# A change to a kernel

A Trainium2 kernel in Tile. Each change is traced through the code before it is run; then its result is given, and at the end why.

## The inputs

From the reference program:

~~~python
D_MODEL = 1024
BATCH = 1
SEQ = 256
DEPTH = 1
N_MIXERS = 4
EPS = 1e-6
CONV_WIDTH = 31
HGRN_EXPAND = 128
HGRN_HEADS = D_MODEL // HGRN_EXPAND
HGRN_CHUNK = 64
POOL_WINDOWS = (2, 4, 8, 16)
POOL_GROUPS = len(POOL_WINDOWS)
POOL_DIM = D_MODEL // POOL_GROUPS
SB_HEADS = 16
SB_HEAD_DIM = D_MODEL // SB_HEADS
SB_BLOCK = 128
MOE_GROUPS = 4
MOE_EXPERTS_PER_GROUP = 8
MOE_EXPERTS = MOE_GROUPS * MOE_EXPERTS_PER_GROUP
MOE_TOP_K = 2
MOE_HIDDEN = D_MODEL // 2
MOE_BLOCK = 128
DEPTH_2 = 2
N_A = DEPTH_2 // 2
N_B = DEPTH_2 - N_A
H_A = 16
NOPE_A = 64
ROPE_A = 32
V_A = 64
Q_LORA = 768
KV_LORA = 256
WIDTH_A = H_A * V_A
QBLOCK = 128
H_B = 16
HD_B = 64
WIDTH_B = H_B * HD_B
MOBA_BLOCK = 256
MOBA_TOPK = 3
QCHUNK = 8
THETA = 10000.0
LN_EPS = 1e-5
RMS_EPS = 1e-6
ALPHA = (2 * DEPTH_2) ** 0.25
BETA = (8 * DEPTH_2) ** (-0.25)
_drawn_inputs = setup_inputs
def setup_inputs(seed=0):
    out = dict(first_inputs(seed))
    for name, value in second_inputs(seed + 1).items():
        if name != "x":
            out[name + "_2"] = value
    return out
def setup_inputs(seed=0):
    import zlib
    import numpy as np
    out = dict(_drawn_inputs(seed))
    spreads = {}
    factors = {'ada_b': 3.007,
     'norm_mix_g': 5.403,
     'conv_b_in': 8.0,
     'conv_b_dw': 7.356,
     'conv_ln_g': 4.909,
     'conv_ln_b': 6.692,
     'moe_b_rg': 8.0,
     'moe_b_re': 8.0,
     'mla_q_norm_2': 8.0,
     'mla_kv_norm_2': 8.0}
    for name, (base, spread) in spreads.items():
        noise = np.random.default_rng([zlib.crc32(name.encode()), seed]).standard_normal(out[name].shape)
        drawn = base * np.exp(spread * noise) if base else spread * noise
        out[name] = __import__('jax').numpy.asarray(drawn.astype(out[name].dtype))
    for name, factor in factors.items():
        out[name] = (out[name] * factor).astype(out[name].dtype)
    return out
~~~

## The kernel

This version passes the check below. Parts that the changes do not touch are left out, as marked.

~~~python
from contextlib import ExitStack
import concourse.bass as bass
import concourse.tile as tile
from concourse import mybir
F32 = mybir.dt.float32
F32R = mybir.dt.float32r
I32 = mybir.dt.int32
AF = mybir.ActivationFunctionType
OP = mybir.AluOpType
AX = mybir.AxisListType
P = 128
T = 256
NT = 2
D = 1024
KD = 8
E = 32
FH = 512
CAP = 64
TAPS = 31
PADL = 31
UW = PADL + T
VW = 284
EPS = 1e-6
NH = 16
QL = 768
KVL = 256
RD = 32
ALPHA = 4.0 ** 0.25
LN_EPS = 1e-5
BIG = 1.0e30
V_C, V_AB, V_MIX, V_FFN, V_BIN, V_BDW, V_LNG, V_LNB, V_QN, V_KN, V_FIN = 0, 8, 56, 64, 72, 88, 96, 104, 112, 118, 120
V_ROWS = 128
W_LG, W_LB = 0, 8
# ... lines 34 to 36 left out
CONV_PE = (4, 5, 6, 7)
VV_N = (1, 2)
VV_ACT = [(n, b) for n in VV_N for b in range(4)]
WSP = 4
LN_DVE = tuple(range(8))
HALVED = (3,)
ADA_AT = (2, 8, 8, 8)
CONV = ((0,), (4,), (1,), (5,), (6,), (2, 3), (7,))
PRE = 2
LAST_CUT = 4
RING_A = 3
RING_B = 3
RING_D_AT = 2
RING_D = 2
OVF_AT = 20
TC_ACT = (1,3,5,7)
SPLIT_AHEAD = 2
TC_FIRST = 3
TC_TAGS = ("pt", "pt", "sc2", "sc3")
KR_ACT = 1
KN_ACT = (1, 3)
ROT_Q = ("pj","sc3")
ROT_KV = ("pj", "sc0", "sc3", "sc1")
ROT_Q0 = ("pj", "pj")
ROT_OUT = ("pj", "pj", "sc0", "sc1")
ROT_B = ("pj", "pj", "sc0", "sc1")
QC_ACT = (0,1)
SPLIT_FIRST = 2
SPLIT_EARLY = 2
GATE_A = ()
GATE_B = (0, 1)
OUT_A = 4, 1
OUT_B = 4, 2
WARM = 3
SPLIT_WAIT = 2
FIN_ACT = ((0, 1), (1, 0))
CQ_FIRST = 2
def pieces():
    out = []
    def add(shape, *key):
        out.append((key, shape))
    def add_ada(v):
        for h in range(2):
            add((KD, 512), "ada", v * D + h * 512)
# ... lines 81 to 90 left out
    def add_moe(e, part):
        add(((KD, FH), (KD, FH), (4, D))[part], "moe", e, part)
# ... lines 93 to 115 left out
PIECES, WO_AT, MOE_FROM, MOE_TO = pieces()
class Weights:
    def __init__(self, nc, pools, ahead):
        self.nc, self.pools, self.ahead = nc, pools, ahead
        self.src, self.tiles, self.nload, self.nget, self.cap = [], [], 0, 0, 1 << 30
        self.named, self.cuts = {}, {}
    def add(self, ap, shape, pool=None):
        if pool is None:
            pool = self.pools.pop(0)
            self.pools.append(pool)
        self.src.append((ap, shape, pool))
    def fill(self, upto):
        while self.nload < min(upto, self.cap, len(self.src)):
# ... lines 129 to 132 left out
            t = self.named.get(pool, pool).tile([P, 4096], F32, name="w", tag="w")
# ... lines 134 to 143 left out
    def peek(self, n):
        self.fill(self.nget + n + 1)
        return self.tiles[self.nget + n]
    def get(self):
        i = self.nget
        self.fill(i + 1 + self.ahead)
        self.nget += 1
        t = self.tiles[i]
        self.tiles[i] = None
        return t
def build(tc, A, out, dbg=None, stop=None):
# ... lines 155 to 157 left out
    PSUM = bass.MemoryType.PSUM
    def dump(name, t):
        if name in dbg:
            nc.sync.dma_start(dbg[name], t)
    def mm(o, l, r, start, stop):
        ins = nc.tensor.matmul(o, l, r, start=start, stop=stop)
        if pe_order:
            tc.keep_in_program_order(ins)
        return ins
    def tr(o, i):
        ins = nc.tensor.transpose(o, i, ident)
        if pe_order:
            tc.keep_in_program_order(ins)
    pe_order = []
    const = ctx.enter_context(tc.tile_pool(name="const", bufs=1))
    ring_a = ctx.enter_context(tc.tile_pool(name="ring_a", bufs=RING_A))
    ctxR, ctxE = ExitStack(), ExitStack()
    ring_b = ctxR.enter_context(tc.tile_pool(name="ring_b", bufs=RING_B))
# ... lines 176 to 183 left out
    W = Weights(nc, order, 2 * (RING_A + RING_B))
    flat, at = A["wst"], 0
# ... lines 186 to 204 left out
    rt = ctxR.enter_context(tc.tile_pool(name="rt", bufs=1))
    ctxH = ExitStack()
    hx = ctxH.enter_context(tc.tile_pool(name="hx", bufs=1, side="right"))
    pre = ctxB.enter_context(tc.tile_pool(name="pre", bufs=1))
    cst = const.tile([P, C_SEL], F32, name="cst")
    cstp = pre.tile([P, C_N - C_SEL], F32, name="cstp")
    vec = const.tile([P, V_ROWS], F32, name="vec")
    x2 = const.tile([P, NT, D], F32, name="x2")
    vraw = pre.tile([P, P], F32, name="vraw")
# ... lines 214 to 218 left out
    ident = cst[:, C_ID:C_ID + P]
    slot64 = cst[:, C_SLOT:C_SLOT + CAP]
    sel, tri, id4, i32 = (cstp[:, c - C_SEL:c - C_SEL + n] for c, n in ((C_SEL, P), (C_TRI, P), (C_ID4, 32), (C_I32, 32)))
    ones = pre.tile([P, P], F32, name="ones")
    nc.vector.memset(ones, 1.0)
    mean1 = pre.tile([P, P], F32, name="mean1")
    nc.vector.memset(mean1, 1.0 / D)
    crep = pre.tile([P, KD, 32], F32, name="crep")
    modc = const.tile([P, 48], F32, name="modc")
    zeros = pre.tile([P, 74], F32, name="zeros")
    nc.vector.memset(zeros, 0.0)
    aff = const.tile([P, 4, KD], F32, name="aff")
    small = const.tile([P, 16], F32, name="small")
    expn = const.tile([P, 8], F32, name="expn")
    nc.gpsimd.memset(expn, -0.5)
    def rsqrt(dst, ss, scale, eps):
        n = dst.shape[-1]
        nc.vector.tensor_scalar(dst, ss, scale, eps, op0=OP.mult, op1=OP.add)
        return nc.gpsimd.tensor_tensor(out=dst, in0=dst, in1=expn[:, :n], op=OP.pow)
    def split(hi, lo, src, eng=None):
        a = nc.scalar.copy(hi, src)
        return a, (eng or nc.vector).tensor_sub(lo, src, hi.bitcast(F32))
    def scaled_split(hi, lo, src, g):
        a = nc.scalar.activation(hi, src, AF.Identity, scale=g)
        return a, nc.vector.scalar_tensor_tensor(lo, src, g, hi.bitcast(F32), op0=OP.mult, op1=OP.subtract)
    def ada_part(psp, pool, ps=None):
        w = W.get()
        pt = psp.tile([P, 512], F32, name="adp", tag="adp")
        for k in range(KD):
            j = k % 4
            mm(pt[32 * j:32 * j + 32, :], crep[:, k, :], w[:, k, :], k < 4, k >= 4)
        if ps is None:
            ps = pool.tile([P, 512], F32, name="ads", tag="ads")
        nc.scalar.copy(ps, pt)
        return ps
    def ada_cols(v, psp, pool):
        for h in range(2):
            ps = ada_part(psp, pool)
            pc = psp.tile([P, 4, 4, 32], F32, name="adc", tag="adc")
            for q in range(4):
                nc.tensor.transpose(pc[:, q].rearrange("p j r -> p (j r)"), ps[:, P * q:P * q + P], ident)
            c = slice(8 * v + 4 * h, 8 * v + 4 * h + 4)
            nc.vector.reduce_sum(modc[:, c], pc[:, :, :, 0], axis=AX.X)
            nc.vector.tensor_add(modc[:, c], modc[:, c], vec[:, V_AB + 8 * v + 4 * h:V_AB + 8 * v + 4 * h + 4])
    def ada_row(v, h, ps, psp):
        pr = psp.tile([P, 512], F32, name="adr", tag="adr")
        mm(pr, sel, ps, True, False)
        for q in range(4):
            r = V_AB + 8 * v + 4 * h + q
            mm(pr[:, P * q:P * q + P], ident[:, r:r + 1].to_broadcast([P, P]), vraw, False, q == 3)
        nc.scalar.copy(ps, pr)
    wk = ctxB.enter_context(tc.tile_pool(name="wk", bufs=2))
    ctxP = ExitStack()
    xy = ctxP.enter_context(tc.tile_pool(name="xy", bufs=1))
    ctxV = ExitStack()
    cv = ctxV.enter_context(tc.tile_pool(name="cv", bufs=1))
    ctxS = ExitStack()
    wsp = ctxS.enter_context(tc.tile_pool(name="wsp", bufs=WSP))
    psA = ctxB.enter_context(tc.tile_pool(name="psA", bufs=1, space=PSUM))
    psU = ctxB.enter_context(tc.tile_pool(name="psU", bufs=2, space=PSUM))
    wr = pre.tile([P, KD, 36], F32, name="wr")
    br = pre.tile([P, 36], F32, name="br")
    wdw = pre.tile([P, KD, TAPS], F32, name="wdw")
    wcol = pre.tile([P, 256], F32, name="wcol")
    pv = psU.tile([P, P], F32, name="pv", tag="tp")
# ... lines 284 to 294 left out
    sq = xy.tile([P, D], F32, name="sq", tag="up")
    st = pre.tile([P, 8], F32, name="st")
# ... lines 297 to 299 left out
    xn = xy.tile([P, NT, D], F32, name="xn", tag="y")
    for t in range(NT):
        nc.vector.tensor_scalar(xn[:, t, :], x2[:, t, :], st[:, 2 + t:3 + t], None, op0=OP.mult)
    def transpose_k(src, k):
        pt = psU.tile([P, T], F32, name="pt", tag="tp")
        for t in range(NT):
            nc.tensor.transpose(pt[:, P * t:P * t + P], src[:, t, P * k:P * k + P], ident)
        return pt
    ada_cols(1, psA, wk)
    xT = xy.tile([P, KD, T], F32, name="xT", tag="up")
# ... lines 310 to 315 left out
    def halves(w, c0):
        ws = []
        for i in range(2):
            wh = wsp.tile([P, 4, P], F32R, name="wh", tag="wh")
            wl = wsp.tile([P, 4, P], F32R, name="wl", tag="wl")
            split(wh, wl, w[:, 4 * i:4 * i + 4, c0:c0 + P])
            ws.append((wh, wl))
        return ws
    first = halves(W.peek(2), 0)
    ada_cols(0, psA, wk)
    hh = hx.tile([P, KD, T], F32R, name="hh")
    hl = hx.tile([P, KD, T], F32R, name="hl")
# ... lines 328 to 332 left out
    y = xy.tile([P, KD, T], F32, name="y", tag="y")
    def uproj(w, c0, ws=None):
        ws = ws or halves(w, c0)
        pu = psU.tile([P, T], F32, name="pu", tag="pu")
        n = 0
        for k in range(KD):
            wh, wl = ws[k // 4]
            for l, r in ((wh, hh), (wh, hl), (wl, hh)):
                mm(pu, l[:, k % 4, :], r[:, k, :], n == 0, n == 23)
                n += 1
        return pu
    def conv_taps(ms):
        for k in range(TAPS):
            for m in ms:
                u = up[:, m, k + 1:k + 1 + T]
                if k == 0:
                    nc.vector.tensor_scalar(y[:, m, :], u, wdw[:, m, 0:1], vec[:, V_BDW + m:V_BDW + m + 1],
                                            op0=OP.mult, op1=OP.add)
                else:
                    nc.vector.scalar_tensor_tensor(y[:, m, :], u, wdw[:, m, k:k + 1], y[:, m, :],
                                                   op0=OP.mult, op1=OP.add)
    def conv_pe(m, n):
        py = psU.tile([P, T], F32, name="py", tag="pu") if n else psA.tile([P, T], F32, name="py", tag="adr")
        cvp = (cv, cv2)[n % 2]
        vs, ws = [], []
        for b in range(4):
            bb = 4 * m + b
            vv = cvp.tile([P, VW], F32, name="vv", tag=f"vv{b}")
# ... lines 361 to 363 left out
            else:
                pvv = psU.tile([P, VW], F32, name="pvv", tag="tp")
# ... lines 366 to 369 left out
            wb = cvp.tile([P, 8, 32], F32, name="wb", tag=f"wb{b}")
# ... lines 371 to 379 left out
    for q in range(4):
        w = W.get()
        for i in range(2):
# ... lines 383 to 385 left out
            if up is None:
                up = xy.tile([P, KD, UW], F32, name="up", tag="up")
                nc.gpsimd.memset(up[:, :, 0:PADL], 0.0)
            sg = wk.tile([P, T], F32, name="sg", tag="sg")
# ... lines 390 to 396 left out
    cv2 = ctxV.enter_context(tc.tile_pool(name="cv2", bufs=1))
    ring_c = ctxE.enter_context(tc.tile_pool(name="ring_c", bufs=1, side="right"))
# ... lines 399 to 401 left out
    mp = wk.tile([P, T], F32, name="mp", tag="mp", bufs=1)
    CONV_ORDER = [k for g in CONV for k in g]
    asum = wk.tile([P, T], F32, name="asum", tag="asum", bufs=1)
    ssum = wk.tile([P, T], F32, name="ssum", tag="ssum", bufs=1)
    def running_sum(i, acc, new, first):
        if i == first + 1:
            nc.gpsimd.tensor_add(acc, y[:, CONV_ORDER[first], :], new)
        elif i > first:
            nc.gpsimd.tensor_add(acc, acc, new)
    def products(col, src, stop):
        for t in range(NT):
            mm(pst[:, col + t:col + t + 1], src[:, P * t:P * t + P], mean1[:, 0:1], False, stop and t == NT - 1)
    def chunk_stats(i, k):
        nc.vector.tensor_sub(y[:, k, :], y[:, k, :], mp)
        if i < 6:
            s2 = ssum if i == 0 else wk.tile([P, T], F32, name="s2", tag="sg")
# ... lines 418 to 426 left out
        elif i > 5:
            s2 = wk.tile([P, T], F32, name="s2", tag="sg")
# ... lines 429 to 432 left out
    g2b = rt.tile([P, D], F32, name="g2b")
    def ada_at(i):
# ... lines 435 to 438 left out
        if i == ADA_AT[1]:
            ada_cols(3, psA, wk)
            sw = pre.tile([P, KD, 36], F32, name="sw")
            s36 = pre.tile([P, 36], F32, name="s36")
            nc.vector.tensor_tensor(out=sw, in0=wr, in1=modc[:, 24:32].unsqueeze(2).to_broadcast([P, KD, 36]), op=OP.mult)
            nc.vector.reduce_sum(s36, sw.rearrange("p k n -> p n k"), axis=AX.X)
            pc36 = psA.tile([P, 36], F32, name="pc36", tag="adc")
# ... lines 446 to 454 left out
    for group in CONV:
        if group[0] in CONV_PE:
# ... lines 457 to 459 left out
        for k in group:
            if i < PRE:
                running_sum(i, asum, y[:, k, :], 0)
            if i == PRE - 1:
                pmp = psA.tile([P, T], F32, name="pmp", tag="pmu")
# ... lines 465 to 467 left out
                pms = psA.tile([P, T], F32, name="pms", tag="pmu")
                pst = psA.tile([P, 4], F32, name="pst", tag="adr")
# ... lines 470 to 479 left out
    wsp = ctxP.enter_context(tc.tile_pool(name="wsp", bufs=WSP))
# ... lines 481 to 487 left out
    rst = wk.tile([P, T], F32, name="rst", tag="mp", bufs=1)
    for t in range(NT):
        nc.vector.tensor_scalar(rst[:, P * t:P * t + P], ident, st[:, t:t + 1], None, op0=OP.mult)
    prs = psA.tile([P, T], F32, name="prs", tag="adr")
# ... lines 492 to 494 left out
    yh = xy.tile([P, KD, T], F32R, name="yh", tag="up")
    xt = ctxP.enter_context(tc.tile_pool(name="xt", bufs=1))
    yl = xt.tile([P, KD, T], F32R, name="yl")
    for k in range(KD):
        nc.vector.tensor_mul(y[:, k, :], y[:, k, :], prs)
        ys = wk.tile([P, T], F32, name="ysl", tag="ht")
# ... lines 501 to 509 left out
    pl = psA.tile([P, 74], F32, name="pl", tag="pmu")
    mm(pl, ones, zeros, True, False)
    def wout(ms, wss):
        parts = []
        for m, ws in zip(ms, wss):
            parts.append((ws, psU.tile([P, T], F32, name="po", tag="pu")))
        for k in range(KD):
            for ws, po in parts:
                wh, wl = ws[k // 4]
                mm(po, wh[:, k % 4, :], yh[:, k, :], k == 0, False)
                mm(po, wh[:, k % 4, :], yl[:, k, :], False, False)
                mm(po, wl[:, k % 4, :], yh[:, k, :], False, k == KD - 1)
        return [q[1] for q in parts]
    def before(m):
        nc.scalar.copy(x2T[:, m, :], transpose_k(x2, m))
    def residual(m, po):
        nc.vector.scalar_tensor_tensor(x2T[:, m, :], po, modc[:, 16 + m:17 + m], x2T[:, m, :], op0=OP.mult, op1=OP.add)
    def after(m):
        s2 = qsum if m == 0 else wk.tile([P, T], F32, name="s2", tag="sg")
# ... lines 529 to 537 left out
        pt = psU.tile([P, NT, P], F32, name="pt", tag="tp")
# ... lines 539 to 541 left out
    qsum = wk.tile([P, T], F32, name="qsum", tag="ssum", bufs=1)
# ... lines 543 to 560 left out
    after(KD - 1)
    dump("x2", x2)
    del yh, yl, y, x2T
    ctxP.close()
    ring_d = ctxE.enter_context(tc.tile_pool(name="ring_d", bufs=RING_D, side="right"))
# ... lines 566 to 568 left out
    rsqrt(st[:, 6:8], pl[:, 72:74], 1.0 / D, EPS)
    nc.scalar.activation(expn[:, 4:5], st[:, 6:7], AF.Exp, scale=0.0)
    rs2 = rt.tile([P, NT], F32, name="rs2")
    nc.vector.tensor_copy(rs2, st[:, 6:8])
    lg = pre.tile([P, NT, 36], F32, name="lg")
    for t in range(NT):
        nc.vector.scalar_tensor_tensor(lg[:, t, :], pl[:, 36 * t:36 * t + 36], st[:, 6 + t:7 + t], br, op0=OP.mult, op1=OP.add)
    dump("lg", lg)
    posp = rt.tile([P, NT, E], F32, name="posp")
    G = rt.tile([P, NT, E], F32, name="G")
    r1 = pre.tile([P, NT, 16], F32, name="r1")
# ... lines 580 to 582 left out
    g4 = pre.tile(B4, F32, name="g4")
    eq4 = pre.tile(B4, F32, name="eq4")
    em = pre.tile(B32, F32, name="em")
    t32 = pre.tile(B32, F32, name="t32")
    oh1 = pre.tile(B32, F32, name="oh1")
    oh2 = pre.tile(B32, F32, name="oh2")
    def first_max(val, n, mx, oh, tmp):
        b = [P, NT, n]
        nc.vector.reduce_max(mx, val, axis=AX.X)
        nc.vector.tensor_tensor(out=tmp, in0=val, in1=mx.to_broadcast(b), op=OP.is_lt)
        nc.vector.scalar_tensor_tensor(tmp, tmp, 64.0, i32[:, 0:n].unsqueeze(1).to_broadcast(b),
                                       op0=OP.mult, op1=OP.add)
        nc.vector.tensor_reduce(out=r1[:, :, 15:16], in_=tmp, op=OP.min, axis=AX.X)
        nc.vector.tensor_tensor(out=oh, in0=tmp, in1=r1[:, :, 15:16].to_broadcast(b), op=OP.is_equal)
# ... lines 597 to 617 left out
    pp = psA.tile([P, NT, E], F32, name="pp", tag="adc")
# ... lines 619 to 621 left out
    nc.vector.scalar_tensor_tensor(posp, pp, 1.0, oh1, op0=OP.add, op1=OP.mult)
# ... lines 623 to 627 left out
    ring_f = ctxE.enter_context(tc.tile_pool(name="ring_f", bufs=1, side="right"))
# ... lines 629 to 637 left out
    mo = ctxC.enter_context(tc.tile_pool(name="mo", bufs=1))
    pacc = ctxC.enter_context(tc.tile_pool(name="pacc", bufs=1, space=PSUM))
    pme = ctxC.enter_context(tc.tile_pool(name="pme", bufs=2, space=PSUM))
    acc = [[pacc.tile([P, 512], F32, name=f"acc{t}{j}") for j in range(2)] for t in range(NT)]
    def one_hots(n, pcol, slots):
        oh = mo.tile([P, NT, n, CAP], F32, name="oh")
        for t in range(NT):
            for i in range(n):
                nc.vector.tensor_scalar(oh[:, t, i], slots, pcol(i, t), rs2[:, t:t + 1], op0=OP.is_equal, op1=OP.mult)
        return oh
    def gather(oh, xg, ks, w, pg=None):
        if pg is None:
            pg = pme.tile([P, 512], F32, name="pg", tag="x")
        for i, k in enumerate(ks):
            for t in range(NT):
                mm(pg[:, P * i:P * i + w], x2[:, t, P * k:P * k + P], oh[:, t].rearrange("p e s -> p (e s)"), t == 0, t == 1)
        for i, k in enumerate(ks):
            pk = pg[:, P * i:P * i + w]
            if k % 2:
                nc.vector.tensor_scalar(xg[:, k, :w], pk, aff[:, 1, k:k + 1], modc[:, 24 + k:25 + k],
                                        op0=OP.mult, op1=OP.add)
            else:
                nc.scalar.activation(xg[:, k, :w], pk, AF.Identity, scale=aff[:, 1, k:k + 1],
                                     bias=modc[:, 24 + k:25 + k])
    ig = mo.tile([P, NT, P + 2 * E], F32R, name="ig")
    for t in range(NT):
        nc.scalar.copy(ig[:, t, 0:P], ident)
    nc.scalar.copy(ig[:, :, P:P + E], G)
    nc.vector.tensor_sub(ig[:, :, P + E:], G, ig[:, :, P:P + E].bitcast(F32))
    def scatter_matrix(e, between):
        oh = mo.tile([P, NT, 3, CAP], F32R, name="ohs")
        for t in range(NT):
            for i in range(3):
                nc.vector.tensor_scalar(oh[:, t, i], slot64, posp[:, t, e + i % 2:e + i % 2 + 1], None, op0=OP.is_equal)
        se = mo.tile([P, 2, T], F32R, name="se")
        gs = mo.tile([P, 2, 2], F32, name="gs", tag="gs", bufs=2)
        for i in range(2):
            pt = pme.tile([P, NT, P + 2 * E], F32, name="pt2", tag="x")
            for t in range(NT):
                mm(pt[:, t, :], oh[:, t, i:i + 2].rearrange("p e s -> p (e s)"), ig[:, t, :], True, True)
            nc.scalar.copy(se[:, i, :].rearrange("p (t q) -> p t q", t=NT), pt[:, :, 0:P])
            nc.vector.tensor_reduce(out=gs[:, i, :],
                                    in_=pt[:, :, P:].rearrange("p t (h e) -> p e t h", h=2)[:, e:e + 2],
                                    op=OP.add, axis=AX.XY)
            del pt
            if i == 0:
                between()
        return se, gs
    def gated_scatter_matrix(pc, gc, slots):
        pt = pme.tile([P, T], F32, name="pt3", tag="x")
        for t in range(NT):
            go = mo.tile([P, 2, CAP], F32, name="go", tag="hid")
            for i in range(2):
                nc.vector.tensor_scalar(go[:, i], slots, pc[:, t:t + 1], gc[:, t:t + 1], op0=OP.is_equal, op1=OP.mult)
            tr(pt[:, P * t:P * t + P], go.rearrange("p e s -> p (e s)"))
            del go
        se = mo.tile([P, T], F32, name="sef", tag="se")
        nc.scalar.copy(se, pt)
        return se
    def proj_in(pgu, i, xs, w, k0=0, n=KD):
        for k in range(k0, k0 + n):
            for j in range(2):
                mm(pgu[64 * j:64 * j + 64, 256 * i:256 * i + 256], xs(k), w[:, k - k0, 256 * j:256 * j + 256],
                   k == 0, k == KD - 1)
    def hidden(pgu):
        hid = mo.tile([P, 256], F32, name="hid", tag="hid")
        nc.scalar.activation(hid, pgu[:, 0:256], AF.Silu)
        nc.vector.tensor_mul(hid, pgu[:, 256:512], hid)
        return hid
    def hidden_t(hid):
        pt = pme.tile([P, 256], F32, name="pth", tag="x")
        for q in range(2):
            tr(pt[:, P * q:P * q + P], hid[:, P * q:P * q + P])
        hT = mo.tile([P, 2, 2, CAP], F32, name="hTe", tag="hTe")
        nc.vector.tensor_copy(hT, pt.rearrange("p (q j s) -> p q j s", q=2, j=2))
        return hT
    def proj_out(hT, swap, w, between=None):
        pys = pme.tile([P, 512], F32, name="pys", tag="x")
        for c in range(4):
            j, q = c // 2, c % 2
            if c == 2 and between is not None:
                between()
            for i in range(2):
                o = 512 * (i ^ swap)
                mm(pys[64 * i:64 * i + 64, :], hT[:, q, j, :], w(c, o), c == 0, c == 3)
        return pys
    def overflow():
        with tc.For_i(0, E, 1) as e:
            pc = mo.tile([P, NT], F32, name="pc", tag="pc")
            gc = mo.tile([P, NT], F32, name="gc", tag="gc")
            for t in range(NT):
                nc.vector.tensor_copy(pc[:, t:t + 1], posp[:, t, bass.ds(e, 1)])
                nc.vector.tensor_copy(gc[:, t:t + 1], G[:, t, bass.ds(e, 1)])
            def part(n, k, c=0):
                wt = mo.tile([P, 512], F32, name="wo", tag="yh1")
                q = (D * k + c) if n == 2 else 512 * k
                nc.gpsimd.dma_start(wt, A["moe"][bass.ds(e, 1), n, :, q:q + 512].rearrange("o p n -> p (o n)"))
                return wt
            so = mo.tile([P, CAP], F32, name="so", tag="so")
            xg = mo.tile([P, KD, P], F32, name="xg", tag="xg", bufs=2)
            for r in range(1, T // CAP):
                nc.vector.tensor_scalar(so, slot64, float(CAP * r), None, op0=OP.add)
                oh = one_hots(1, lambda i, t: pc[:, t:t + 1], so)
                for q in range(2):
                    gather(oh, xg, range(4 * q, 4 * q + 4), CAP)
                se = gated_scatter_matrix(pc, gc, so)
                pgu = pme.tile([P, 512], F32, name="pgu", tag="x")
                for i, n in enumerate((0, 1)):
                    for k in range(KD):
                        proj_in(pgu, i, lambda k: xg[:, k, 0:CAP], part(n, k).unsqueeze(1), k, 1)
                hid = hidden(pgu)
                del pgu
                pys = proj_out(hidden_t(hid), 0, lambda c, o: part(2, c, o))
                ys = mo.tile([P, 512], F32, name="yse", tag="yh0")
                for j in range(2):
                    nc.vector.tensor_mul(ys[64 * j:64 * j + 64, :], pys[64 * j:64 * j + 64, :],
                                         g2b[64 * j:64 * j + 64, 512 * j:512 * j + 512])
                del pys, hid
                for t in range(NT):
                    for j in range(2):
                        mm(acc[t][j], se[64 * j:64 * j + 64, P * t:P * t + P], ys[64 * j:64 * j + 64, :], False, False)
                del se, ys
    def scatter(item, t, first, last, js=(1, 0)):
        for j in js:
            for q in range(2):
                ins = mm(acc[t][j], item[0][:, j, P * t:P * t + P], item[1][j][q], first and q == 0, last and q == 1)
        return ins
    def start(e, xg, i, pgu, w, half=None):
        k0, n = (0, KD) if half is None else (KD // 2 * half, KD // 2)
        proj_in(pgu, i, lambda k: xg[:, k, CAP * (e % 2):CAP * (e % 2) + CAP], w[:, k0:k0 + n], k0, n)
    def group(e):
        return (one_hots(2, lambda i, t: posp[:, t, e + i:e + i + 1], slot64),
                mo.tile([P, KD, P], F32, name="xg", tag="xg", bufs=2))
    def most_slots(mxi):
        mx = mo.tile([P, 2], F32, name="mx")
        nc.vector.reduce_max(mx[:, 0:1], posp.rearrange("p t e -> p (t e)"), axis=AX.X)
        pm = pme.tile([1, P], F32, name="pm", tag="x")
        nc.tensor.transpose(pm, mx[:, 0:1], ident)
        nc.vector.reduce_max(mx[0:1, 1:2], pm, axis=AX.X)
        nc.vector.tensor_copy(mxi, mx[0:1, 1:2])
    mxi = rt.tile([1, 1], I32, name="mxi")
    nxt = group(0)
    for q in range(4):
        gather(*nxt, range(2 * q, 2 * q + 2), P, acc[q // 2][q % 2])
    done = hid = hn = None
    def ahead():
        nonlocal hn
        hn = hidden_t(hid)
    def put():
        for t in range(NT):
            scatter(done, t, e < 4, False)
    for e in range(E):
        if e % 2 == 0:
            xg = nxt[1]
            nxt = None
        if e == OVF_AT:
            put()
        if e == OVF_AT:
            W.cap = 1 << 30
            rv = nc.values_load(mxi[0:1, 0:1], min_val=0, max_val=T)
            with tc.If(rv > CAP):
                overflow()
            for t in range(NT):
                for j in range(2):
                    mm(acc[t][j], ident, x2[:, t, 512 * j:512 * j + 512], False, False)
        if e % 2 == 0 and e + 2 < E:
            nxt = group(e + 2)
        if e == 0:
            pgu = pme.tile([P, 512], F32, name="pgu", tag="pgu")
# ... lines 807 to 809 left out
        if hn is None:
            hid = hidden(pgu)
            pgu = None
        if e + 1 < E:
            if e % 2:
                xg = nxt[1]
            pgu = pme.tile([P, 512], F32, name="pgu", tag="pgu")
            start(e + 1, xg, 0, pgu, W.get())
        hT = hidden_t(hid) if hn is None else hn
        hid = hn = None
        if e == 1:
            most_slots(mxi)
        wu = W.get() if e + 1 < E else None
        if e % 2 == 0:
            if e != OVF_AT and e:
                put()
            if nxt is not None:
                for q in range(2):
                    gather(*nxt, range(4 * q, 4 * q + 4), P)
            se, gs = scatter_matrix(e, lambda: start(e + 1, xg, 1, pgu, wu, 0))
            start(e + 1, xg, 1, pgu, wu, 1)
            y = [[mo.tile([P, 512], F32R, name=f"y{q}{j}", tag=f"y{q}{j}") for q in "hl"] for j in range(2)]
        elif wu is not None:
            start(e + 1, xg, 1, pgu, wu)
        del wu
        w = W.get()
        if e == E - 2:
            hid = hidden(pgu)
        pys = proj_out(hT, e % 2, lambda c, o: w[:, c, o:o + 512], ahead if e == E - 2 else None)
        hT = w = None
        yt = mo.tile([P, 512], F32, name="yt")
        for i in range(2):
            j = i ^ (e % 2)
            r = slice(64 * i, 64 * i + 64)
            nc.vector.scalar_tensor_tensor(yt[r, :], pys[r, :], gs[r, j, e % 2:e % 2 + 1], g2b[r, 512 * j:512 * j + 512],
                                           op0=OP.mult, op1=OP.mult)
            split(y[j][0][r, :], y[j][1][r, :], yt[r, :])
        del pys, yt
        if e % 2:
            done = (se, y)
            del se, y, gs
    pe_order.clear()
    ctxE.close()
    ctxD = ExitStack()
    sp = ctxD.enter_context(tc.tile_pool(name="sp", bufs=4, side="right"))
    class Splits:
        def __init__(self):
            self.plan, self.ready, self.held, self.n = [], [], {}, 0
            self.after = ()
        def add(self, piece, view, shape):
            self.plan.append((piece, view, shape))
        def make(self):
# ... lines 862 to 874 left out
            h = sp.tile([P, 1024], F32R, name="sh", tag="sh")[:, :m].rearrange(pat, **kw)
            l = sp.tile([P, 1024], F32R, name="sl", tag="sl")[:, :m].rearrange(pat, **kw)
# ... lines 877 to 881 left out
        def get(self):
            while self.n < len(self.plan) and len(self.ready) <= SPLIT_AHEAD:
                self.make()
            return self.ready.pop(0)
    S = Splits()
    def plan_chunks(piece, cs, k=KD):
        for c in cs:
            S.add(piece, lambda w, c=c: w[:, :, P * c:P * c + P], (k, P))
    def plan_rows(piece, n):
        for k0 in range(0, KD, 2):
            S.add(piece, lambda w, k0=k0: w[:, k0:k0 + 2, :], (2, n))
    def plan_kv(c, s_):
        S.add("ukv", lambda w: w.rearrange("p k (h s d) -> p k h s d", s=2, d=64)[:, :, 8 * c:8 * c + 8, s_, :],
              (2, 8, 64))
    def plan_q(i):
        for c in (2, 0, 1):
            S.add(f"uq{i}", lambda w, c=c: (w.rearrange("p k (h d) -> p k h d", d=96)[:, :, :, 64:96] if c == 2 else
                                            w.rearrange("p k (h d) -> p k h d", d=96)[:, :, 2 * c:2 * c + 2, 0:64]),
                  (6, 4, 32) if c == 2 else (6, 2, 64))
# ... lines 901 to 929 left out
    pw = pme.tile([P, 512], F32, name="pw", tag="pgu")
    for i in range(WARM):
        with tc.issue_after(last.ins):
            last = mm(pw, ident, g2b[:, 0:512], True, True)
    del done, xg, pw
    junk = mo.tile([P, KD, P], F32, name="junk", tag="xg", bufs=2)[:, 0:4].rearrange("p a b -> p (a b)")
    sts = const.tile([P, 16], F32, name="sts")
# ... lines 937 to 950 left out
    S.after = (a, v)[:SPLIT_WAIT]
# ... lines 952 to 957 left out
        S.ready, S.held = [], {}
# ... lines 959 to 961 left out
    tl = ctxD.enter_context(tc.tile_pool(name="tl", bufs=1))
    t8 = ctxD.enter_context(tc.tile_pool(name="t8", bufs=7))
    tw = ctxD.enter_context(tc.tile_pool(name="tw", bufs=2))
    ps = ctxD.enter_context(tc.tile_pool(name="ps", bufs=1, space=PSUM))
    tbl = tl.tile([P, T_N], F32, name="tbl")
    nc.scalar.dma_start(tbl, A["tbl"])
    one1 = tl.tile([P, 1], F32, name="one1")
    nc.vector.memset(one1, 1.0)
    v2 = tl.tile([P, 32], F32, name="v2")
    v2r = tl.tile([32, P], F32, name="v2r")
    nc.scalar.dma_start(v2r, A["vecs2"])
    def tab(a, n=T):
        return tbl[:, a:a + n]
    def rows(*aps):
        t = big("rows", shape=(2, D))
        for i, ap in enumerate(aps):
            nc.scalar.dma_start(t[:, i, :], ap.to_broadcast([P, D]))
        return t
    def big(name, dt=F32, shape=(KD, T)):
        return t8.tile([P, *shape], dt, name=name, tag="t8")
    def to_channels(ts, src, g_col, b_col, hi, lo):
        c = slice(P * ts[0], P * ts[-1] + P)
        n = P * len(ts)
        for k in range(KD):
            tag = TC_TAGS[k % len(TC_TAGS)]
            pt = ps.tile([P, n], F32, name="pt", tag=tag, bufs=2 if tag == "pt" else 1)
# ... lines 988 to 993 left out
            xf = tw.tile([P, n], F32, name="xf", tag="xf")
# ... lines 995 to 1003 left out
    def accumulator(n):
        tag = rotation.pop(0)
        rotation.append(tag)
        return ps.tile([P, n], F32, name="pj", tag=tag, bufs=2 if tag == "pj" else 1)
    def proj_t(wh, wl, kk, xh, xl):
        po = accumulator(T)
        for k in range(kk):
            mm(po, wh(k), xh[:, k, :], k == 0, False)
            mm(po, wh(k), xl[:, k, :], False, False)
            mm_last[:] = mm(po, wl(k), xh[:, k, :], False, k == kk - 1),
        return po
    mm_last = []
    def chunk_t(kk, xh, xl, pat=None):
        wh, wl = S.get()
        if pat is not None:
            wh, wl = wh.rearrange(pat), wl.rearrange(pat)
        return proj_t(lambda k: wh[:, k], lambda k: wl[:, k], kk, xh, xl)
    def proj_tok(n, xh, xl, held=2, cut=1):
        pieces = [(0, accumulator(n), slice(0, n))]
        for i in range(cut):
            pieces.append((1, accumulator(n // cut), slice(n // cut * i, n // cut * (i + 1))))
        def part(t, po, cols, k0, wh, wl):
            c = slice(P * t, P * t + P)
            for k in range(2):
                q = k0 + k
                mm(po, xh[:, q, c], wh[:, k, cols], q == 0, False)
                mm(po, xl[:, q, c], wh[:, k, cols], False, False)
                mm(po, xh[:, q, c], wl[:, k, cols], False, q == KD - 1)
# ... lines 1032 to 1042 left out
    def rope_end():
        dst, raw, rh, rl, rot, cos, sin = ropes.pop(0)
        pr = ps.tile([P, T], F32, name="pr", tag="pt", bufs=2)
# ... lines 1046 to 1051 left out
        t1 = tw.tile([P, T], F32, name="t1", tag="xf")
# ... lines 1053 to 1058 left out
    def rope_flush():
        while ropes:
            rope_end()
    spare = [0, 1, 2]
    def rope_t(dst, pin, rot, cos, sin):
        raw = tw.tile([P, T], F32, name="raw", tag="raw")
        nc.scalar.copy(raw, pin)
        rh = rl = None
        if rot.dtype == F32R:
            spare.append(spare.pop(0))
            rh, rl = (cqh[:, 2 * spare[0] + i] for i in range(2))
            split(rh, rl, raw)
        ropes.append((dst, raw, rh, rl, rot, cos, sin))
        if len(ropes) > 1:
            rope_end()
    mask = tab(T_MASK)
    def scores(q, k):
        sc = [ps.tile([P, 384], F32, name=f"sc{h}", tag=f"sc{h}") for h in range(4)]
        for t in range(NT):
            n = P * (t + 1)
            o = P * t
            for h in range(4):
                mm(sc[h][:, o:o + n], q(h)[:, P * t:P * t + P], k(h)[:, 0:n], True, True)
        return sc
    def softmax(t, sc, scale, nscale):
        n = P * (t + 1)
        o = P * t
        sm = tw.tile([P, 4, n], F32, name="sm", tag=f"sm{t}")
        st = tw.tile([P, 16], F32, name="st", tag="st", bufs=4)
# ... lines 1088 to 1095 left out
        return sm, st
    def exps(t, sm, st, scale):
        for h in range(4):
            nc.scalar.activation(sm[:, h, :], sm[:, h, :], AF.Exp, bias=st[:, 4 + h:5 + h],
                                 scale=scale if isinstance(scale, float) else scale[:, t:t + 1],
                                 accum_out=st[:, 8 + h:9 + h])
        nc.vector.reciprocal(st[:, 12:16], st[:, 8:12])
    def attend(i, probs, v, sgate, ogh, ogl):
        pts = [tw.tile([P, 384], F32, name="pT", tag="pT", bufs=4) for j in range(4)]
        for t in range(NT):
# ... lines 1106 to 1108 left out
            for kc in range(t + 1):
                pt = ps.tile([P, 4, P], F32, name="ptp", tag="pt", bufs=2)
# ... lines 1111 to 1118 left out
        for c in range(2):
            po = ps.tile([P, T], F32, name="po", tag="pt", bufs=2)
# ... lines 1121 to 1127 left out
            og = tw.tile([P, T], F32, name="og", tag="xf")
            nc.vector.tensor_mul(og, po, sgate[:, c, :])
            split(ogh[:, cc, :], ogl[:, cc, :], og)
    def mixer(xh, xl, queries, keys, v, scale, nscale, ogh, ogl, gate_first):
        rotation[:] = ROT_Q0
        nxt = queries(0)
        rotation[:] = "pj",
        for i in range(4):
# ... lines 1136 to 1138 left out
            sg = tw.tile([P, 2, T], F32, name="sg", tag="sg")
# ... lines 1140 to 1154 left out
    def out_norm(xtok, ogh, ogl, write, held, cut):
        z = big("z", shape=(NT, D))
        bs = tw.tile([P, NT, 2 * cut, 6], F32, name="bs", tag="bs")
        mv = tw.tile([P, NT, 2], F32, name="mv", tag="mv")
        rs = tw.tile([P, NT, 2], F32, name="rs", tag="rs")
# ... lines 1160 to 1179 left out
    pk = [z[0] for z in proj_tok(KVL + RD, xh, xl)]
# ... lines 1181 to 1184 left out
    junk = fg[:, 1, 512:512 + T]
# ... lines 1186 to 1196 left out
    cqh = tl.tile([P, 6, T], F32R, name="cqh")
    cql = tl.tile([P, 6, T], F32R, name="cql")
    sqq = big("sqq", shape=(6, T))
    def latent_q(i):
        pq = chunk_t(KD, xh, xl)
        scaled_split(cqh[:, i, :], cql[:, i, :], pq, vec[:, V_QN + i:V_QN + i + 1])
        nc.scalar.activation(sqq[:, i, :], pq, AF.Square)
        if 0 < i < 5:
            nc.gpsimd.tensor_add(sqq[:, 0, :], sqq[:, 0, :], sqq[:, i, :])
    for i in range(CQ_FIRST):
        latent_q(i)
    ckh = tl.tile([P, 2, T], F32R, name="ckh")
    ckl = tl.tile([P, 2, T], F32R, name="ckl")
    for k in range(2):
        pt = ps.tile([P, T], F32, name="ptc", tag="pt", bufs=2)
# ... lines 1212 to 1215 left out
    kr4 = tl.tile([P, NT, 3, RD], F32, name="kr4")
    nc.vector.tensor_copy(kr4, kr3.unsqueeze(2).to_broadcast([P, NT, 3, RD]))
    ptk = ps.tile([P, T], F32, name="ptk", tag="sc2")
# ... lines 1219 to 1248 left out
    with tc.issue_after(pn_last.ins):
        pst = ps.tile([P, 8], F32, name="pst", tag="pt", bufs=2)
# ... lines 1251 to 1253 left out
        rq = tl.tile([P, 2 * NT], F32, name="rq")
# ... lines 1255 to 1270 left out
    pv2 = ps.tile([P, 32], F32, name="pv2", tag="pt", bufs=2)
# ... lines 1272 to 1274 left out
    def mla_q(i):
        qc = tw.tile([P, 4, T], F32, name="qc", tag="qn")
# ... lines 1277 to 1292 left out
    def write4(t, z, mu, rs):
        r, nmr = rs[:, 0:1], rs[:, 1:2]
        nc.vector.scalar_tensor_tensor(nmr, mu, -1.0, r, op0=OP.mult, op1=OP.mult)
        for q in range(4):
            c = slice(256 * q, 256 * q + 256)
            if q % 2:
                a = nc.scalar.activation(x4n[:, t, c], z[:, c], AF.Identity, scale=r, bias=nmr)
            else:
                v = nc.vector.tensor_scalar(x4n[:, t, c], z[:, c], mu, r, op0=OP.subtract, op1=OP.mult)
        return a, v
# ... lines 1303 to 1316 left out
    def values(h):
        pvv = proj_tok(512, xh, xl)
        for t in range(NT):
            nc.scalar.mul(v[:, t, 512 * h:512 * h + 512], pvv[t][0], 0.5)
# ... lines 1321 to 1327 left out
    def moba_q(i):
        qn = tw.tile([P, 2, T], F32, name="qn", tag="qn")
        for c in range(2):
            rope_t([qn[:, c, :]], chunk_t(KD, xh, xl), r64, tab(T_COSB), tab(T_SINB))
        return lambda h: qn[64 * (h % 2):64 * (h % 2) + 64, h // 2, :]
# ... lines 1333 to 1354 left out
def host(inputs):
# ... lines 1356 to 1375 left out
    cst[:, C_ID4:C_ID4 + 32] = np.tile(np.eye(32), (4, 1))
# ... lines 1377 to 1384 left out
    for dim, cc, ss, rr in ((RD, T_COSA, T_SINA, T_R32), (64, T_COSB, T_SINB, T_R64)):
# ... lines 1386 to 1389 left out
        tb[:, cc:cc + T] = np.tile(cos.T, (P // dim, 1))
        tb[:, ss:ss + T] = np.tile(sin.T, (P // dim, 1))
# ... lines 1392 to 1420 left out
def kernel(**inputs):
# ... lines 1422 to 1426 left out
    aps = {n: nc.dram_tensor("in_" + n, v.shape, mybir.dt.from_np(v.dtype), kind="ExternalInput").ap()
           for n, v in arrays.items()}
    out = nc.dram_tensor("out", (T, D), F32, kind="ExternalOutput").ap()
# ... lines 1430 to 1434 left out
~~~

## The check

Each version is built for the chip and then run in the instruction-level simulator with its race detector on. The run must end, and the outputs must be finite and agree with the reference within bounds. A version can fail by a data race, a semaphore race, a deadlock, NaN or inf, wrong values, a read of memory that it has not written, or a refusal by the build. The simulator fills memory that was never written with NaN and refuses most reads of bytes that still belong to an earlier tile. Tile gives a tile its slot at its first write; tiles of one tag take their slots in the order in which the code first writes them, while other ready work may be reordered; a deadlock over slots is found when the kernel is built.

## Change 1, to the kernel above

~~~diff
--- before.py
+++ after.py
@@ -209,7 +209,7 @@
     cst = const.tile([P, C_SEL], F32, name="cst")
     cstp = pre.tile([P, C_N - C_SEL], F32, name="cstp")
     vec = const.tile([P, V_ROWS], F32, name="vec")
-    x2 = const.tile([P, NT, D], F32, name="x2")
+    x2 = pre.tile([P, NT, D], F32, name="x2")
     vraw = pre.tile([P, P], F32, name="vraw")
     nc.sync.dma_start(vraw, A["vecs"])
     nc.sync.dma_start(cst, A["cst"][:, :C_SEL])
@@ -562,6 +562,7 @@
     dump("x2", x2)
     del yh, yl, y, x2T
     ctxP.close()
+    xs = ctxE.enter_context(tc.tile_pool(name="xs", bufs=1, side="right"))
     ring_d = ctxE.enter_context(tc.tile_pool(name="ring_d", bufs=RING_D, side="right"))
     W.named["d"] = ring_d
     W.cap = ring_d_from + RING_D
@@ -570,6 +571,12 @@
     nc.scalar.activation(expn[:, 4:5], st[:, 6:7], AF.Exp, scale=0.0)
     rs2 = rt.tile([P, NT], F32, name="rs2")
     nc.vector.tensor_copy(rs2, st[:, 6:8])
+    xh2 = xs.tile([P, NT, D], F32R, name="xh2")
+    xl2 = xs.tile([P, NT, D], F32R, name="xl2")
+    for t in range(NT):
+        nc.scalar.activation(xh2[:, t, :], x2[:, t, :], AF.Identity, scale=rs2[:, t:t + 1])
+        nc.vector.scalar_tensor_tensor(xl2[:, t, :], x2[:, t, :], rs2[:, t:t + 1], xh2[:, t, :].bitcast(F32),
+                                       op0=OP.mult, op1=OP.subtract)
     lg = pre.tile([P, NT, 36], F32, name="lg")
     for t in range(NT):
         nc.vector.scalar_tensor_tensor(lg[:, t, :], pl[:, 36 * t:36 * t + 36], st[:, 6 + t:7 + t], br, op0=OP.mult, op1=OP.add)
@@ -639,49 +646,52 @@
     pacc = ctxC.enter_context(tc.tile_pool(name="pacc", bufs=1, space=PSUM))
     pme = ctxC.enter_context(tc.tile_pool(name="pme", bufs=2, space=PSUM))
     acc = [[pacc.tile([P, 512], F32, name=f"acc{t}{j}") for j in range(2)] for t in range(NT)]
-    def one_hots(n, pcol, slots):
-        oh = mo.tile([P, NT, n, CAP], F32, name="oh")
+    def one_hots(n, pcol, slots, tag="oh"):
+        oh = mo.tile([P, NT, n, CAP], F32R, name="oh", tag=tag)
         for t in range(NT):
             for i in range(n):
-                nc.vector.tensor_scalar(oh[:, t, i], slots, pcol(i, t), rs2[:, t:t + 1], op0=OP.is_equal, op1=OP.mult)
+                nc.vector.tensor_scalar(oh[:, t, i], slots, pcol(i, t), None, op0=OP.is_equal)
         return oh
     def gather(oh, xg, ks, w, pg=None):
         if pg is None:
             pg = pme.tile([P, 512], F32, name="pg", tag="x")
         for i, k in enumerate(ks):
+            n = 0
             for t in range(NT):
-                mm(pg[:, P * i:P * i + w], x2[:, t, P * k:P * k + P], oh[:, t].rearrange("p e s -> p (e s)"), t == 0, t == 1)
+                for x in (xh2, xl2):
+                    mm(pg[:, w * i:w * i + w], x[:, t, P * k:P * k + P], oh[:, t].rearrange("p e s -> p (e s)"),
+                       n == 0, n == 3)
+                    n += 1
         for i, k in enumerate(ks):
-            pk = pg[:, P * i:P * i + w]
+            pk = pg[:, w * i:w * i + w]
             if k % 2:
                 nc.vector.tensor_scalar(xg[:, k, :w], pk, aff[:, 1, k:k + 1], modc[:, 24 + k:25 + k],
                                         op0=OP.mult, op1=OP.add)
             else:
                 nc.scalar.activation(xg[:, k, :w], pk, AF.Identity, scale=aff[:, 1, k:k + 1],
                                      bias=modc[:, 24 + k:25 + k])
-    ig = mo.tile([P, NT, P + 2 * E], F32R, name="ig")
+    ig = mo.tile([P, P + 4 * E], F32R, name="ig")
+    nc.scalar.copy(ig[:, 2 * E:2 * E + P], ident)
     for t in range(NT):
-        nc.scalar.copy(ig[:, t, 0:P], ident)
-    nc.scalar.copy(ig[:, :, P:P + E], G)
-    nc.vector.tensor_sub(ig[:, :, P + E:], G, ig[:, :, P:P + E].bitcast(F32))
-    def scatter_matrix(e, between):
-        oh = mo.tile([P, NT, 3, CAP], F32R, name="ohs")
-        for t in range(NT):
-            for i in range(3):
-                nc.vector.tensor_scalar(oh[:, t, i], slot64, posp[:, t, e + i % 2:e + i % 2 + 1], None, op0=OP.is_equal)
+        c = (P + 2 * E) * t
+        nc.scalar.copy(ig[:, c:c + E], G[:, t, :])
+        nc.vector.tensor_sub(ig[:, c + E:c + 2 * E], G[:, t, :], ig[:, c:c + E].bitcast(F32))
+    def scatter_matrix(oh, e):
+        pt = pme.tile([P, NT, P + 2 * E], F32, name="pt2", tag="x")
+        for t in range(NT):
+            mm(pt[:, t, :], oh[:, t, e % 4:e % 4 + 2].rearrange("p e s -> p (e s)"), ig[:, 2 * E * t:2 * E * t + P + 2 * E],
+               True, True)
+        pt = pt.rearrange("p t q -> p (t q)")
         se = mo.tile([P, 2, T], F32R, name="se")
-        gs = mo.tile([P, 2, 2], F32, name="gs", tag="gs", bufs=2)
+        gs = mo.tile([P, 2], F32, name="gs", tag="gs", bufs=2)
+        c = slice(2 * E, 2 * E + T)
+        nc.scalar.copy(se[:, 0, :], pt[:, c])
         for i in range(2):
-            pt = pme.tile([P, NT, P + 2 * E], F32, name="pt2", tag="x")
-            for t in range(NT):
-                mm(pt[:, t, :], oh[:, t, i:i + 2].rearrange("p e s -> p (e s)"), ig[:, t, :], True, True)
-            nc.scalar.copy(se[:, i, :].rearrange("p (t q) -> p t q", t=NT), pt[:, :, 0:P])
-            nc.vector.tensor_reduce(out=gs[:, i, :],
-                                    in_=pt[:, :, P:].rearrange("p t (h e) -> p e t h", h=2)[:, e:e + 2],
-                                    op=OP.add, axis=AX.XY)
-            del pt
-            if i == 0:
-                between()
+            nc.scalar.copy(se[64 * i:64 * i + 64, 1, :], pt[64 - 64 * i:128 - 64 * i, c])
+        nc.vector.tensor_reduce(out=gs, in_=pt.rearrange("p (b h e) -> p e b h", b=6, h=2)[:, e:e + 2, 0:6:5, :],
+                                op=OP.add, axis=AX.XY)
+        nc.vector.tensor_copy(gs[64:128, 0:1], gs[0:64, 0:1])
+        nc.vector.tensor_copy(gs[0:64, 1:2], gs[64:128, 1:2])
         return se, gs
     def gated_scatter_matrix(pc, gc, slots):
         pt = pme.tile([P, T], F32, name="pt3", tag="x")
@@ -734,12 +744,11 @@
                 nc.gpsimd.dma_start(wt, A["moe"][bass.ds(e, 1), n, :, q:q + 512].rearrange("o p n -> p (o n)"))
                 return wt
             so = mo.tile([P, CAP], F32, name="so", tag="so")
-            xg = mo.tile([P, KD, P], F32, name="xg", tag="xg", bufs=2)
+            xg = mo.tile([P, KD, CAP], F32, name="xgo", tag="yl0")
             for r in range(1, T // CAP):
                 nc.vector.tensor_scalar(so, slot64, float(CAP * r), None, op0=OP.add)
-                oh = one_hots(1, lambda i, t: pc[:, t:t + 1], so)
-                for q in range(2):
-                    gather(oh, xg, range(4 * q, 4 * q + 4), CAP)
+                oh = one_hots(1, lambda i, t: pc[:, t:t + 1], so, "yl1")
+                gather(oh, xg, range(KD), CAP)
                 se = gated_scatter_matrix(pc, gc, so)
                 pgu = pme.tile([P, 512], F32, name="pgu", tag="x")
                 for i, n in enumerate((0, 1)):
@@ -764,10 +773,10 @@
         return ins
     def start(e, xg, i, pgu, w, half=None):
         k0, n = (0, KD) if half is None else (KD // 2 * half, KD // 2)
-        proj_in(pgu, i, lambda k: xg[:, k, CAP * (e % 2):CAP * (e % 2) + CAP], w[:, k0:k0 + n], k0, n)
+        proj_in(pgu, i, lambda k: xg[:, k, CAP * (e % 4):CAP * (e % 4) + CAP], w[:, k0:k0 + n], k0, n)
     def group(e):
-        return (one_hots(2, lambda i, t: posp[:, t, e + i:e + i + 1], slot64),
-                mo.tile([P, KD, P], F32, name="xg", tag="xg", bufs=2))
+        return (one_hots(4, lambda i, t: posp[:, t, e + i:e + i + 1], slot64),
+                mo.tile([P, KD, 4 * CAP], F32, name="xg", tag="xg"))
     def most_slots(mxi):
         mx = mo.tile([P, 2], F32, name="mx")
         nc.vector.reduce_max(mx[:, 0:1], posp.rearrange("p t e -> p (t e)"), axis=AX.X)
@@ -778,8 +787,9 @@
     mxi = rt.tile([1, 1], I32, name="mxi")
     nxt = group(0)
     for q in range(4):
-        gather(*nxt, range(2 * q, 2 * q + 2), P, acc[q // 2][q % 2])
-    done = hid = hn = None
+        gather(*nxt, range(2 * q, 2 * q + 2), 4 * CAP, acc[q // 2][q % 2])
+    oh, xg = nxt
+    nxt = done = hid = hn = None
     def ahead():
         nonlocal hn
         hn = hidden_t(hid)
@@ -787,9 +797,6 @@
         for t in range(NT):
             scatter(done, t, e < 4, False)
     for e in range(E):
-        if e % 2 == 0:
-            xg = nxt[1]
-            nxt = None
         if e == OVF_AT:
             put()
         if e == OVF_AT:
@@ -797,11 +804,16 @@
             rv = nc.values_load(mxi[0:1, 0:1], min_val=0, max_val=T)
             with tc.If(rv > CAP):
                 overflow()
+            rd = mo.tile([P, NT], F32, name="rd")
+            nc.vector.reciprocal(rd, rs2)
+            dg = mo.tile([P, 2, NT, P], F32R, name="dg", tag="yt")
             for t in range(NT):
-                for j in range(2):
-                    mm(acc[t][j], ident, x2[:, t, 512 * j:512 * j + 512], False, False)
-        if e % 2 == 0 and e + 2 < E:
-            nxt = group(e + 2)
+                scaled_split(dg[:, 0, t], dg[:, 1, t], ident, rd[:, t:t + 1])
+            for t in range(NT):
+                for d, x in ((0, xh2), (0, xl2), (1, xh2)):
+                    for j in range(2):
+                        mm(acc[t][j], dg[:, d, t], x[:, t, 512 * j:512 * j + 512], False, False)
+            del dg
         if e == 0:
             pgu = pme.tile([P, 512], F32, name="pgu", tag="pgu")
             for i in range(2):
@@ -811,8 +823,6 @@
             hid = hidden(pgu)
             pgu = None
         if e + 1 < E:
-            if e % 2:
-                xg = nxt[1]
             pgu = pme.tile([P, 512], F32, name="pgu", tag="pgu")
             start(e + 1, xg, 0, pgu, W.get())
         hT = hidden_t(hid) if hn is None else hn
@@ -823,11 +833,13 @@
         if e % 2 == 0:
             if e != OVF_AT and e:
                 put()
-            if nxt is not None:
-                for q in range(2):
-                    gather(*nxt, range(4 * q, 4 * q + 4), P)
-            se, gs = scatter_matrix(e, lambda: start(e + 1, xg, 1, pgu, wu, 0))
-            start(e + 1, xg, 1, pgu, wu, 1)
+            se, gs = scatter_matrix(oh, e)
+            start(e + 1, xg, 1, pgu, wu)
+            if e % 4 == 2 and e + 2 < E:
+                del oh, xg
+                oh, xg = group(e + 2)
+                for q in range(4):
+                    gather(oh, xg, range(2 * q, 2 * q + 2), 4 * CAP)
             y = [[mo.tile([P, 512], F32R, name=f"y{q}{j}", tag=f"y{q}{j}") for q in "hl"] for j in range(2)]
         elif wu is not None:
             start(e + 1, xg, 1, pgu, wu)
@@ -837,11 +849,11 @@
             hid = hidden(pgu)
         pys = proj_out(hT, e % 2, lambda c, o: w[:, c, o:o + 512], ahead if e == E - 2 else None)
         hT = w = None
-        yt = mo.tile([P, 512], F32, name="yt")
+        yt = mo.tile([P, 512], F32, name="yt", tag="yt")
         for i in range(2):
             j = i ^ (e % 2)
             r = slice(64 * i, 64 * i + 64)
-            nc.vector.scalar_tensor_tensor(yt[r, :], pys[r, :], gs[r, j, e % 2:e % 2 + 1], g2b[r, 512 * j:512 * j + 512],
+            nc.vector.scalar_tensor_tensor(yt[r, :], pys[r, :], gs[r, e % 2:e % 2 + 1], g2b[r, 512 * j:512 * j + 512],
                                            op0=OP.mult, op1=OP.mult)
             split(y[j][0][r, :], y[j][1][r, :], yt[r, :])
         del pys, yt
@@ -851,6 +863,8 @@
     pe_order.clear()
     ctxE.close()
     ctxD = ExitStack()
+    xq = ctxD.enter_context(tc.tile_pool(name="xq", bufs=1, side="right"))
+    x2 = xq.tile([P, NT, D], F32, name="x3")
     sp = ctxD.enter_context(tc.tile_pool(name="sp", bufs=4, side="right"))
     class Splits:
         def __init__(self):
@@ -931,8 +945,8 @@
     for i in range(WARM):
         with tc.issue_after(last.ins):
             last = mm(pw, ident, g2b[:, 0:512], True, True)
-    del done, xg, pw
-    junk = mo.tile([P, KD, P], F32, name="junk", tag="xg", bufs=2)[:, 0:4].rearrange("p a b -> p (a b)")
+    del done, oh, xg, pw
+    junk = mo.tile([P, KD, 4 * CAP], F32, name="junk", tag="xg")[:, 0:2].rearrange("p a b -> p (a b)")
     sts = const.tile([P, 16], F32, name="sts")
     for j in (1, 0):
         for t in range(NT):
~~~

### Trace

1. Hunks in order.
 - `x2` moves from `const` to `pre` (8 KiB).
 - New right-side pool `xs` on ctxE, holding `xh2`, `xl2`: [P,2,1024] F32R, 8 KiB each, filled from `x2` and `rs2`.
 - `one_hots` gives unscaled F32R and takes a tag. `gather` runs four F32R matmuls per chunk at stride `w`.
 - `ig` becomes [P,256]. `scatter_matrix` uses one PSUM tile and swaps the halves by copies. `gs` becomes [P,2].
 - Overflow: `xg` goes on tag `yl0`, its one-hots on `yl1`.
 - `start` indexes `e % 4`; `group` covers four experts with one `xg` slot of 8 KiB; the loop is rearranged.
 - Residual goes through `dg` (tag `yt`) times `xh2`, `xl2`.
 - `yt` gets an explicit tag, `gs` two indices. `x3` sits in the new pool `xq` on ctxD. The `junk` shape changes.

2. `x2` lifetime. Are there reads after `pre` ends? Printed readers are `xn`, `transpose_k(x2, m)`, the `xh2`/`xl2` split, the old gather and the old residual. The last two now read `xh2`/`xl2`, and the split precedes the router code, where `pre` tiles such as `lg` are still being made. The name is then rebound to `x3` after `ctxE.close()`. The lines that fill it (937 to 950) are left out; the residual is already in `acc`, so nothing printed needs its old contents.

3. The split. `rs2` is written by `nc.vector.tensor_copy(rs2, st[:, 6:8])` just above. ScalarE writes `xh2[:, t, :]` with a [P,1] scale; VectorE writes `x2*rs2 - xh2`. Both operate from SBUF on partitions 0..127. Together they give the scaled rows to nearly fp32, so dropping `rs2` from the one-hot is made up here. The overflow one-hots drop it too, and they also gather from `xh2`/`xl2`.

4. `gather`. Main use: w=256, two chunks, columns 0:256 and 256:512 of one 2 KiB bank. For each chunk, n = 0,1,2,3 visits (t0,h),(t0,l),(t1,h),(t1,l), with start at 0 and stop at 3. The second chunk's start clears the bits of the whole bank; does that lose chunk 0? Its group is already complete, and the Trainium skill's PSUM page says a first matmul clears bits and not data. Overflow: w=64, eight chunks, 8*64 = 512, one bank. `xg` there is [P,8,64], and `proj_in` reads `xg[:, k, 0:CAP]`.

5. `ig` and `pt`. `ig` columns: 0:32 G0 high, 32:64 G0 low, 64:192 ident, then 192:224 and 224:256 G1 high and low. For t=0 the slice is 0:192, for t=1 it is 64:256. Flattened, `pt` holds G0 (64), ident part t0 (128), ident part t1 (128), G1 (64): 384 columns, 1536 bytes, one bank. `c = slice(64, 320)` is the two ident parts in t order, right for `se[:, 0, :]`.

6. Swapped copies. For i=0, `se[0:64, 1]` takes `pt[64:128]`; for i=1, `se[64:128, 1]` takes `pt[0:64]`. The old second product used `oh[:, t, 1:3]`, experts e+1 then e: identical. Is a ScalarE move between partition halves legal? Each operand is one dim-0 range of 64 partitions, starting at 0 or 64, and there is a single tensor input. The skill states no rule that input and output partitions be the same.

7. Gates. `p (b h e)` with b=6 is 6*64 = 384; `0:6:5` picks b=0 and b=5, the G0 and G1 blocks. The sum runs over b and h, so `gs[p, i]` is the gate for expert e+i. Valid after the reduce: rows 0:64 in column 0, rows 64:128 in column 1. The two copies fill the other halves. At e even, rows i use j=i, and `scatter` pairs y[1] with the swapped `se`: rows 64:128 there are expert e, column 0, as filled. At e odd, rows 0:64 use j=1, which is expert e in the swapped version, column 1, filled. Neither copy overwrites a half that the other reads.

8. Loop by hand. Before it: `group(0)`, four gathers into the four `acc` banks, `oh, xg = nxt`. e=0: start(1, part 0), `oh[0:2]`, start(1, part 1). e=1: start(2), columns 128:192. e=2: start(3,0), `oh[2:4]`, start(3,1), then `group(4)` and four gathers. e=3: start(4) from the new `xg`, columns 0:64. e=20: `xg` of 20..23 exists since e=18. e=26 makes group 28; e=30 fails `e + 2 < E`. Every expert has its block. Lines 807 to 809 (e=0) are left out; `xg` is bound by then.

9. Do the single slots of `oh` and `xg` close a circle? At e=2 the old `oh` is last read by `scatter_matrix`, the old `xg` by `start(3, xg, 1, ...)`. Both precede the new gathers in PE program order, and after those the new `xg` is next read at e=3. No earlier instruction waits for the new tiles. Tag `x` keeps two slots: one `pt` is drained by ScalarE and VectorE, then four `pg` tiles rotate, each evacuated into the free `xg`, then `pys`. Banks: `acc` 4, `x` 2, `pgu` 2, total 8.

10. Overflow tags. `put()` at e=20 reads all four y tiles before the branch; inside, `yh0`, `yh1`, `yl0`, `yl1` have four distinct uses. `xgo` takes 2 KiB, exactly the slot, and the one-hots 512 bytes. `oh` and `xg` of the outer loop are no longer disturbed. The next y tiles come after the branch.

11. Residual. `rd = 1/rs2`; `dg` is [P,2,2,128], 2 KiB, the same size as `yt`. Diagonal matrices equal their transposes, so the matmul scales row p by rd[p]. The terms are dh*xh, dh*xl and dl*xh; the omitted dl*xl is second order. All use start=False on banks opened by `put()` at e=2. The `yt` of e=19 is finished before, the one of e=20 comes after. The new name `rd` is written before `scaled_split` reads it.

12. Space in the MoE phase, in bytes. Rings 3+3+1+2+1 slots of 16384: 163840. `const`: cst at least 768, vec 512, modc 192, aff 128, small 64, expn 32, sts 64: 1760. `rt`: 4096+32+256+256+32 = 4672. `xs`: 16384. `mo`: oh 2048, ig 1024, se 2048, gs 64, hid 1024, hTe 1024, pc and gc 64, so 256, xg 8192, y 8192, yt 2048, rd and mx 64: 26048. Total 212704, against about 212,800. That fits by about 100 bytes on the printed tiles; C_SEL and the left-out tiles could alter it. Sharing `yl0`, `yl1` and `yt` keeps the sum under.

13. Other phases. While `pre` and `wk` are open with `ring_c`, `xs` and `ring_d`: 7 ring slots fewer than the full set plus `ring_f` and `mo` absent. Correction to that count: a, b, c and d make 9 slots, 147456, plus `xs` 16384, about 19 KB of `pre`, 11 KB of `wk` and 6.4 KB of `const` and `rt`, near 200 KB. Whether `pre` closes before `ring_f` opens is in left-out lines. In the tail, `xq` adds the 8 KiB that `const` gave up.

14. Tail. `del done, oh, xg, pw` finds all four bound. `junk[:, 0:2]` is 2*256 = 512 columns as before. `x3` reuses right-side bytes after ctxE; the last `xh2`/`xl2` reads are the gathers at e=26, and Tile orders the reuse.

15. Weighing. No printed line gives a wrong index, an unwritten read or a slot circle. The likeliest failure is the build refusing for space, with only about 100 bytes left; step 12's sum closes it as far as the printed tiles allow. The riskiest new access is the half-swapped `se` and `gs`, closed by the copies of steps 6 and 7. The forecast is a pass.

Verdict before the run: it passes the check (chance of passing: 77 in 100).

### Result

The version passed the check. It also gave the right result on a Trainium2 chip.

## Why change 1 passed

A near version deadlocked:

~~~text
DeadlockException: Deadlock detected!
Tile oh_3912 (needed by I-3890, BassTileConditionalBlock from kernel.py::805) is waiting for a slot of tag 'oh' (without tag= or offset=, a tile's tag is its name) of pool 'mo' (bufs=1); all of that tag's slots are held by oh_3733.
Tile w_4417 (needed by I-4418, InstDMACopy from kernel.py::141) is waiting for a slot of tag 'w' (without tag= or offset=, a tile's tag is its name) of pool 'ring_b' (bufs=3); all of that tag's slots are held by w_3524, w_3588, w_3651.
[cut]
~~~

From that version to this one:

~~~diff
--- before.py
+++ after.py
@@ -210,5 +210,5 @@
     cstp = pre.tile([P, C_N - C_SEL], F32, name="cstp")
     vec = const.tile([P, V_ROWS], F32, name="vec")
-    x2 = const.tile([P, NT, D], F32, name="x2")
+    x2 = pre.tile([P, NT, D], F32, name="x2")
     vraw = pre.tile([P, P], F32, name="vraw")
     nc.sync.dma_start(vraw, A["vecs"])
@@ -573,5 +573,5 @@
     nc.vector.tensor_copy(rs2, st[:, 6:8])
     xh2 = xs.tile([P, NT, D], F32R, name="xh2")
-    xl2 = x2.bitcast(F32R)
+    xl2 = xs.tile([P, NT, D], F32R, name="xl2")
     for t in range(NT):
         nc.scalar.activation(xh2[:, t, :], x2[:, t, :], AF.Identity, scale=rs2[:, t:t + 1])
@@ -647,6 +647,6 @@
     pme = ctxC.enter_context(tc.tile_pool(name="pme", bufs=2, space=PSUM))
     acc = [[pacc.tile([P, 512], F32, name=f"acc{t}{j}") for j in range(2)] for t in range(NT)]
-    def one_hots(n, pcol, slots):
-        oh = mo.tile([P, NT, n, CAP], F32R, name="oh")
+    def one_hots(n, pcol, slots, tag="oh"):
+        oh = mo.tile([P, NT, n, CAP], F32R, name="oh", tag=tag)
         for t in range(NT):
             for i in range(n):
@@ -748,5 +748,5 @@
             for r in range(1, T // CAP):
                 nc.vector.tensor_scalar(so, slot64, float(CAP * r), None, op0=OP.add)
-                oh = one_hots(1, lambda i, t: pc[:, t:t + 1], so)
+                oh = one_hots(1, lambda i, t: pc[:, t:t + 1], so, "yl1")
                 gather(oh, xg, range(KD), CAP)
                 se = gated_scatter_matrix(pc, gc, so)
@@ -837,4 +837,5 @@
             start(e + 1, xg, 1, pgu, wu)
             if e % 4 == 2 and e + 2 < E:
+                del oh, xg
                 oh, xg = group(e + 2)
                 for q in range(4):
@@ -863,4 +864,6 @@
     ctxE.close()
     ctxD = ExitStack()
+    xq = ctxD.enter_context(tc.tile_pool(name="xq", bufs=1, side="right"))
+    x2 = xq.tile([P, NT, D], F32, name="x3")
     sp = ctxD.enter_context(tc.tile_pool(name="sp", bufs=4, side="right"))
     class Splits:
@@ -943,5 +946,5 @@
         with tc.issue_after(last.ins):
             last = mm(pw, ident, g2b[:, 0:512], True, True)
-    del done, xg, pw
+    del done, oh, xg, pw
     junk = mo.tile([P, KD, 4 * CAP], F32, name="junk", tag="xg")[:, 0:2].rearrange("p a b -> p (a b)")
     sts = const.tile([P, 16], F32, name="sts")
~~~

The riskiest place is the `overflow()` branch at `e == OVF_AT` (20). `group` now serves four experts, so the `oh` made at e=18 is still read by `scatter_matrix(oh, e)` at e=20 and e=22, after the branch. Pool `mo` has `bufs=1`, so tag `oh` has one slot.

In the near version `one_hots` inside the branch used that same tag. The conditional block needed the slot before it could start, while the reads that would free it come after the block. The message says so: `oh_3912`, needed by `BassTileConditionalBlock`, waits on `oh_3733`, likely the tile of `group(20)`. The `ring_b` wait is likely downstream.

Passing `"yl1"` moves the branch's one-hots to a y slot. `put()` reads all four y tiles before `tc.If`, and the next y tiles are created after it. The need is 2*1*64*4 = 512 bytes in a 2048-byte slot, and `yl1` has no other user in the branch.

The earlier kernel shared tag `oh` safely because its outer one-hots were read only by `gather`, while the scatter had its own `ohs`.

The deciding rule, one slot held until its tile's last reader, comes from the code's `bufs=1` and the message.

The trace in hindsight. The forecast was right. Step 10 decided it: `put()` comes before the branch, the four y tags have four distinct uses, and the outer `oh` is left alone. It did not spell out the circle that a shared `oh` tag makes, and step 15 ranked the half swaps as riskier.

Step 13 is false at "7 ring slots fewer than the full set": 3+3+1+2 = 9 of 10 is one fewer, as its own next sentence implies.

Step 12 recounts to 212704 and about 100 bytes left, but assumes C_SEL and unseen tiles. Step 13 leaves open when `pre` closes, and step 6 rested partly on an absent rule. The pass settles space in the build; the chip's right result supports the half-swapped copies.

To carry over. When a change makes a `bufs=1` tile live across a conditional block, check every allocation of that tag inside the block, and move it to a slot whose last reader precedes the block and whose next writer follows it.
